# A change to a kernel

A Trainium2 kernel in raw Bass. Each change is traced through the code before it is run; then its result is given, and at the end why.

## The inputs

From the reference program:

~~~python
D_MODEL = 1024
BATCH = 1
SEQ = 1024
DEPTH = 1
MEM_LEN = 256
CONV_CH = D_MODEL // 4
CONV_K = 3
DIFF_HEADS = 4
DIFF_QK_DIM = D_MODEL // 16
DIFF_V_DIM = 2 * DIFF_QK_DIM
MEM_HEADS = 4
MEM_HEAD_DIM = D_MODEL // 16
DIFF_QK_TOTAL = DIFF_HEADS * 2 * DIFF_QK_DIM
DIFF_V_TOTAL = DIFF_HEADS * DIFF_V_DIM
MEM_TOTAL = MEM_HEADS * MEM_HEAD_DIM
IN_WIDTH = 3 * CONV_CH + 2 * DIFF_QK_TOTAL + DIFF_V_TOTAL + MEM_TOTAL
MIX_WIDTH = CONV_CH + DIFF_V_TOTAL + MEM_TOTAL
IN_SPLITS = (CONV_CH, 2 * CONV_CH, 3 * CONV_CH,
             3 * CONV_CH + DIFF_QK_TOTAL,
             3 * CONV_CH + 2 * DIFF_QK_TOTAL,
             3 * CONV_CH + 2 * DIFF_QK_TOTAL + DIFF_V_TOTAL)
N_BUCKETS = 32
MAX_DISTANCE = 128
Q_BLOCK = 128
N_EXPERTS = 32
TOP_K = 4
D_EXPERT = D_MODEL
SWIGLU_ALPHA = 1.702
SWIGLU_LIMIT = 7.0
EXPERT_BLOCK = 128
EPS = 1e-5
NEG = -1e30
kernel_name = "hymba_conv_diffattn_mem_moe_block"
_drawn_inputs = setup_inputs
def setup_inputs(seed: int = 0) -> dict:
    key = jax.random.key(seed)
    ks = jax.random.split(key, 20)
    f32 = jnp.float32
    L, D = DEPTH, D_MODEL
    nrm = lambda k, shape, s: jax.random.normal(k, shape, f32) * s
    gain = lambda k, shape: 1.0 + 0.01 * jax.random.normal(k, shape, f32)
    return {
        "x": jax.random.normal(ks[0], (BATCH, SEQ, D), f32),
        "mem": jax.random.normal(ks[1], (BATCH, MEM_LEN, D), f32),
        "rel_bias": nrm(ks[2], (N_BUCKETS, DIFF_HEADS), 0.5),
        "attn_norm_g": gain(ks[3], (L, D)),
        "w_mix_in": nrm(ks[4], (L, D, IN_WIDTH), D ** -0.5),
        "conv_w": nrm(ks[5], (L, CONV_K, CONV_CH), CONV_K ** -0.5),
        "lambda_qk": nrm(ks[6], (L, 4, DIFF_QK_DIM), 0.1),
        "diff_subln_g": gain(ks[7], (L, DIFF_V_DIM)),
        "mem_norm_g": gain(ks[8], (L, D)),
        "w_mem_kv": nrm(ks[9], (L, D, 2 * MEM_TOTAL), D ** -0.5),
        "w_mix_out": nrm(ks[10], (L, MIX_WIDTH, D), MIX_WIDTH ** -0.5),
        "ffn_norm_g": gain(ks[11], (L, D)),
        "router_w": nrm(ks[12], (L, D, N_EXPERTS), D ** -0.5),
        "router_b": nrm(ks[13], (L, N_EXPERTS), 0.01),
        "w_gate_up": nrm(ks[14], (L, N_EXPERTS, D, 2 * D_EXPERT), D ** -0.5),
        "b_gate_up": nrm(ks[15], (L, N_EXPERTS, 2 * D_EXPERT), 0.01),
        "w_down": nrm(ks[16], (L, N_EXPERTS, D_EXPERT, D), D_EXPERT ** -0.5),
        "b_down": nrm(ks[17], (L, N_EXPERTS, D), 0.01),
        "final_norm_g": gain(ks[18], (D,)),
    }
def setup_inputs(seed=0):
    import zlib
    import numpy as np
    out = dict(_drawn_inputs(seed))
    spreads = {}
    factors = {'diff_subln_g': 19.639,
     'mem_norm_g': 23.475,
     'b_gate_up': 34.859,
     'b_down': 118.953,
     'final_norm_g': 193.134,
     'ffn_norm_g': 5.739,
     'router_b': 19.197}
    for name, (base, spread) in spreads.items():
        noise = np.random.default_rng([zlib.crc32(name.encode()), seed]).standard_normal(out[name].shape)
        drawn = base * np.exp(spread * noise) if base else spread * noise
        out[name] = __import__('jax').numpy.asarray(drawn.astype(out[name].dtype))
    for name, factor in factors.items():
        out[name] = (out[name] * factor).astype(out[name].dtype)
    return out
~~~

## The kernel

This version passes the check below. Parts that the changes do not touch are left out, as marked.

~~~python
import math
from contextlib import ExitStack
import numpy as np
import concourse.bass as bass
from concourse import mybir
f32 = mybir.dt.float32
bf16 = mybir.dt.bfloat16
i32 = mybir.dt.int32
u32 = mybir.dt.uint32
ALU = mybir.AluOpType
ACT = mybir.ActivationFunctionType
AX = mybir.AxisListType
P = 128
D = 1024
S = 1024
KD = D // P
NT = S // P
HALF = 512
MEM = 256
HEADS = 4
QK = 64
VD = 128
UW = 256
EXPERTS = 32
TOPK = 4
BUCKETS = 32
MAX_DISTANCE = 128
EPS = 1e-5
NEG = -1e30
LAM_INIT = 0.8 - 0.6 * math.exp(-0.3 * 0)
ALPHA = 1.702
LIMIT = 7.0
SCALE = QK ** -0.5
SLOTS = 12
PHASE1_SLOTS = 4
GU_UNITS = 8
DOWN_UNITS = 4
CAP = 384
BLOCKS = CAP // P
MAX_ITEMS = EXPERTS + S * TOPK // CAP
ENTRIES = MAX_ITEMS + 2
SIZES = [64, 96, 128, 160, 192, 224, 256, 320, 384]
LIST = EXPERTS * S
LIST_PAD = P
ROWS = S + P
LINE = S + P
def distance_one_hot():
    n = np.arange(S - 1, -1, -1, dtype=np.int32)
    exact = BUCKETS // 2
    nf = np.maximum(n, 1).astype(np.float32)
    large = exact + (np.log(nf / np.float32(exact)) / np.float32(math.log(MAX_DISTANCE / exact))
                     * np.float32(BUCKETS - exact)).astype(np.int32)
    bucket = np.where(n < exact, n, np.minimum(large, BUCKETS - 1))
    return (np.arange(BUCKETS)[:, None] == bucket[None, :]).astype(np.float32)
def hymba_kernel(nc, a, out):
    ctx = ExitStack()
    with ctx:
        def sb(name, shape, dt=f32):
            return ctx.enter_context(nc.sbuf_tensor(name, shape, dt))
        def sem(name):
            return ctx.enter_context(nc.semaphore(name))
        line_d = nc.dram_tensor("bias_line", (HEADS, LINE), f32, kind="Internal").ap()
        h_d = nc.dram_tensor("normed_rows", (ROWS, D), f32, kind="Internal").ap()
        acc_d = nc.dram_tensor("residual_rows", (ROWS, D), f32, kind="Internal").ap()
        list_d = nc.dram_tensor("expert_lists", (LIST + LIST_PAD, 2), f32, kind="Internal").ap()
# ... lines 66 to 68 left out
        r_bias = sb("region_bias", [P, 4096])
        r_mem = sb("region_mem", [P, 3072])
        work = sb("work", [P, 6144])
        def slot(s):
            return ring[:, s, :].rearrange("p (k c) -> p k c", k=KD)
# ... lines 74 to 86 left out
        wk = work[:, :].rearrange("p (s n) -> p s n", n=1024)
        xg = r_v[:, 0:BLOCKS * D].rearrange("p (b n) -> p b n", b=BLOCKS)
        xT = r_bias[:, 0:KD * CAP].rearrange("p (k t) -> p k t", k=KD)
        actT = r_mem[:, 0:KD * CAP].rearrange("p (k t) -> p k t", k=KD)
        flat_mix = mixT[:, :, :].rearrange("p k t -> p (k t)")
        yT = flat_mix[:, 0:KD * CAP].rearrange("p (k t) -> p k t", k=KD)
        y_rows = flat_mix[:, KD * CAP:KD * CAP + BLOCKS * D].rearrange("p (b n) -> p b n", b=BLOCKS)
# ... lines 94 to 96 left out
        ident = sb("ident", [P, P])
        tri = sb("tri", [P, P], bf16)
        ones_b = sb("ones_b", [P, P], bf16)
        vecs = sb("vecs", [30, P])
        vecT = sb("vecT", [P, 30])
        attn_g, mem_g, ffn_g = (vecT[:, 8 * n:8 * n + 8] for n in range(3))
        taps = vecT[:, 24:30]
# ... lines 104 to 137 left out
        e_rstd = sb("e_rstd", [P, NT])
        h2T = wk[:, 5, :].rearrange("p (k t) -> p k t", k=KD)
# ... lines 140 to 163 left out
        table = sb("table", [4, 64], i32)
        idx_next = sb("idx_next", [P, BLOCKS, 2])
        idx_now = sb("idx_now", [P, BLOCKS, 2])
        idx_last = sb("idx_last", [P, BLOCKS, 2])
        nothing = sb("nothing", [1, 2 * BLOCKS, 16])
        ps = ctx.enter_context(nc.psum_tensor("ps", [P, 8, 512], f32))
        names = (
# ... lines 171 to 178 left out
            "units_used", "gate_ready", "gate_read", "sig_ready", "up_ready", "up_read", "act_ready",
            "down_ready", "yT_act", "yT_dve", "xT_ps", "xT_act", "xT_dve", "idx_in", "idx_moved", "bias_now",
# ... lines 181 to 184 left out
        s_gather = [sem(f"gathered{b}") for b in range(BLOCKS)]
        s_scatter = [sem(f"scattered{b}") for b in range(BLOCKS)]
        s_yps = [sem(f"y_ps{b}") for b in range(BLOCKS)]
        s_yact = [sem(f"y_act{b}") for b in range(BLOCKS)]
        s_ydve = [sem(f"y_dve{b}") for b in range(BLOCKS)]
        s_final = [sem(f"final_in{n}") for n in range(4)]
# ... lines 191 to 233 left out
        def group_source(g):
            bank = ps[:, g % 8, :]
            kind = groups[g][1]
            if kind in ("v", "km", "vm"):
                return bank.rearrange("p (a n) -> p a n", a=2)
            return {"line": bank[0:HEADS, :], "bdn": bank[:, 0:256]}.get(kind, bank)
        NG = len(groups)
        first_of = {kind: min(g for g in range(NG) if groups[g][1] == kind) for kind in ("line", "bgu", "rev")}
        conv_ready = max(g for g in range(NG) if groups[g][0] in (0, 1, 2))
        block = ctx.enter_context(nc.Block())
        @block.sync
        def _(sp):
            x_v = a["x"][0]
            mem_v = a["mem"][0]
            def load_x(t):
                if t >= 4:
                    sp.wait_ge(s["x_turned"], t - 3)
                src = x_v[P * t:P * t + P, :] if t < NT else mem_v[P * (t - NT):P * (t - NT) + P, :]
                sp.dma_start(wk[:, t % 4, :], src).then_inc(s_x[t % 4], 16)
            def load_unit(n):
                if n >= PHASE1_SLOTS:
                    last = max(g for g in range(NG) if groups[g][0] == n - PHASE1_SLOTS)
                    sp.wait_ge(s["proj_done"], last + 1)
                sp.dma_start(slot(n % PHASE1_SLOTS), units[n]).then_inc(s_w[n % PHASE1_SLOTS], 16)
            sp.dma_start(wk[:, 0, :], x_v[0:P, :]).then_inc(s_x[0], 16)
            for n, name in enumerate(("attn_norm_g", "mem_norm_g", "ffn_norm_g")):
                sp.dma_start(vecs[8 * n:8 * n + 8, :], a[name][0].rearrange("(k p) -> k p", p=P)).then_inc(s["vecs_in"], 16)
            sp.dma_start(vecs[24:30, :], a["conv_w"][0].rearrange("t (c p) -> (t c) p", p=P)).then_inc(s["vecs_in"], 16)
            for t in range(1, 4):
# ... lines 263 to 292 left out
            for i in range(NT + 1):
# ... lines 294 to 307 left out
            def unit_source(e, u):
                if u < GU_UNITS:
                    col = D * (u % 2) + UW * (u // 2)
                    w = w_gu
                else:
                    col = UW * (u - GU_UNITS)
                    w = w_dn
                return w[:, bass.ds(e, 1), :, col:col + UW].rearrange("p e k n -> p (e k) n")
# ... lines 316 to 320 left out
            with sp.Fori(0, MAX_ITEMS) as k:
                here = sp.value_load(table[2:3, bass.ds(k + 2, 1)], min_val=0, max_val=CAP + 1)
                with sp.If(here > 0):
                    e = sp.value_load(table[0:1, bass.ds(k + 2, 1)], min_val=0, max_val=EXPERTS - 1)
                    for u in range(SLOTS):
                        sp.wait_ge(s["units_used"], k * SLOTS + (u + 1))
                        sp.dma_start(slot(u), unit_source(e, u)).then_inc(s_w[u], 16)
            for b in range(BLOCKS):
                sp.wait_ge(s_scatter[b], 16 * (MAX_ITEMS + 2))
            for t in range(NT):
                if t >= 4:
# ... lines 332 to 344 left out
        def _(pool):
# ... lines 346 to 388 left out
            def load_list(entry):
                first = pool.value_load(table[1:2, entry], min_val=0, max_val=LIST + LIST_PAD - CAP)
                pool.dma_start(idx_next[:, :, :], list_d[bass.ds(first, CAP), :].rearrange("(b p) two -> p b two", p=P))\
                    .then_inc(s["idx_in"], 16)
            def gather(entry):
                size = pool.value_load(table[2:3, entry], min_val=0, max_val=CAP + 1)
                for b in range(BLOCKS):
                    with pool.If(size > P * b + 1):
                        pool.indirect_dma_start(
                            xg[:, b, :], None, h_d[:, :],
                            bass.IndirectOffsetOnAxis(ap=idx_next.bitcast(i32)[:, b, 0:1], axis=0)).then_inc(s_gather[b], 16)
                    with pool.Else():
                        pool.dma_start(nothing[0:1, 2 * b, :], ident[0:1, 0:16]).then_inc(s_gather[b], 16)
# ... lines 402 to 406 left out
            pool.tensor_copy(idx_now[:, :, :], idx_next[:, :, :]).then_inc(s["idx_moved"], 1)
            with pool.Fori(0, MAX_ITEMS + 1) as it:
                size_now = pool.value_load(table[2:3, bass.ds(it + 1, 1)], min_val=0, max_val=CAP + 1)
                size_last = pool.value_load(table[2:3, bass.ds(it, 1)], min_val=0, max_val=CAP + 1)
                with pool.If(size_now > 0):
                    for b in range(BLOCKS):
                        pool.wait_ge(s_gather[b], it * 16 + 16)
                    pool.wait_ge(s["idx_moved"], it + 1)
                    load_list(bass.ds(it + 2, 1))
                    pool.wait_ge(s["xT_ps"], it * KD + KD)
                    pool.wait_ge(s["idx_in"], it * 16 + 32)
                    gather(bass.ds(it + 2, 1))
                for b in range(BLOCKS):
# ... lines 420 to 441 left out
                    pool.tensor_copy(idx_now[:, :, :], idx_next[:, :, :]).then_inc(s["idx_moved"], 1)
        @block.tensor
        def _(pe):
            def mm(o, l, r, first, last):
                return pe.matmul(o, l, r, start=first, stop=last)
            pe.wait_ge(s["ident_made"], 1)
            pe.wait_ge(s["vecs_in"], 64)
            pe.transpose(ps[:, 0, 0:30], vecs[:, :], ident[0:30, 0:30]).then_inc(s["vecT_ps"], 1)
            for t in range(10):
                pe.wait_ge(s["x_normed"], t + 1)
                if t == 0:
                    pe.wait_ge(s["vecT_made"], 1)
                if t in (4, 8):
                    pe.wait_ge(s["h_act"], t)
# ... lines 456 to 534 left out
            NU = NT * HEADS
# ... lines 536 to 619 left out
            pe.wait_ge(s["tab_f"], 1)
            pe.transpose(ps[0:4, 5, 0:64], table_f[:, :], ident[0:64, 0:64]).then_inc(s["tab_ps"], 1)
            pe.wait_ge(s["tab_made"], 1)
            def turn_rows(done):
                for b in range(BLOCKS):
                    pe.wait_ge(s_gather[b], done * 16 + 16)
                for k in range(KD):
                    if k >= 2:
                        pe.wait_ge(s["xT_act"] if k % 2 == 0 else s["xT_dve"], done * 4 + k // 2)
                    for b in range(BLOCKS):
                        last = pe.transpose(ps[:, 6 + k % 2, P * b:P * b + P], xg[:, b, P * k:P * k + P], ident[:, :])
                    last.then_inc(s["xT_ps"], 1)
            def up_products(it, n):
                pe.wait_ge(s["xT_act"], it * 4 + 4)
                pe.wait_ge(s["xT_dve"], it * 4 + 4)
                for j in range(KD):
                    for bank, side, read, ready in ((j % 2, 0, "gate_read", "gate_ready"), (2 + j % 2, 1, "up_read", "up_ready")):
                        u = 2 * (j // 2) + side
                        if j % 2 == 0:
                            pe.wait_ge(s_w[u], it * 16 + (80 if u < PHASE1_SLOTS else 16))
                        pe.wait_ge(s[read], it * 8 + 1 + max(j - 1, 0))
                        for k in range(KD):
                            last = mm(ps[:, bank, 0:n], slot(u)[:, k, P * (j % 2):P * (j % 2) + P], xT[:, k, 0:n], k == 0, k == KD - 1)
                        last.then_inc(s[ready], 1)
                    if j % 2:
                        pe.wait_ge(s["up_ready"], it * 8 + (j + 1))
                        pe.sem_inc(s["units_used"], 2)
            def down_products(it, n):
                pe.wait_ge(s["act_ready"], it * 8 + 9)
                for m in range(KD):
                    u = GU_UNITS + m // 2
                    if m % 2 == 0:
                        pe.wait_ge(s_w[u], it * 16 + 16)
                    pe.wait_ge(s["yT_act"] if m % 2 == 0 else s["yT_dve"], it * 4 + 1 + m // 2)
                    for k in range(KD):
                        last = mm(ps[:, 4 + m % 2, 0:n], slot(u)[:, k, P * (m % 2):P * (m % 2) + P], actT[:, k, 0:n], k == 0, k == KD - 1)
                    last.then_inc(s["down_ready"], 1)
                    if m % 2:
                        pe.wait_ge(s["down_ready"], it * 8 + (m + 1))
                        pe.sem_inc(s["units_used"], 1)
            turn_rows(0)
            with pe.Fori(0, MAX_ITEMS + 1) as it:
                size_last = pe.value_load(table[2:3, bass.ds(it, 1)], min_val=0, max_val=CAP + 1)
                kind_now = pe.value_load(table[3:4, bass.ds(it + 1, 1)], min_val=0, max_val=len(SIZES))
                for c, n in enumerate(SIZES):
                    with pe.If(kind_now == c + 1):
                        up_products(it, n)
                for b in range(BLOCKS):
                    with pe.If(size_last > P * b + 1):
                        pe.wait_ge(s["yT_act"], it * 4 + 1)
                        pe.wait_ge(s["yT_dve"], it * 4 + 1)
                        for half in range(2):
                            if b == 0:
                                pe.wait_ge(s["xT_act"] if half == 0 else s["xT_dve"], it * 4 + 4)
                            else:
                                pe.wait_ge(s_yact[b - 1] if half == 0 else s_ydve[b - 1], it + 1)
                            for m in range(4):
                                last = pe.transpose(ps[:, 6 + half, P * m:P * m + P], yT[:, 4 * half + m, P * b:P * b + P], ident[:, :])
                            last.then_inc(s_yps[b], 1)
                    with pe.Else():
                        pe.drain().then_inc(s_yps[b], 2)
                with pe.If(kind_now > 0):
                    for b in range(BLOCKS):
                        pe.wait_ge(s_yact[b], it + 1)
                        pe.wait_ge(s_ydve[b], it + 1)
                    turn_rows(it + 1)
                for c, n in enumerate(SIZES):
                    with pe.If(kind_now == c + 1):
                        down_products(it, n)
        @block.scalar
        def _(act):
# ... lines 691 to 728 left out
            NU = NT * HEADS
# ... lines 730 to 758 left out
            for i in range(NT + 1):
# ... lines 760 to 763 left out
                if i >= 1:
# ... lines 765 to 772 left out
                    for k in range(4):
                        last = act.activation(h2T[:, k, :], ps[:, 5, P * k:P * k + P], ACT.Identity, scale=ffn_g[:, k:k + 1])
                    last.then_inc(s["e_hT_act"], 1)
# ... lines 776 to 779 left out
            def xT_part(done):
                for k in range(0, KD, 2):
                    act.wait_ge(s["xT_ps"], done * 8 + (k + 1))
                    act.activation(xT[:, k, :], ps[:, 6, 0:CAP], ACT.Identity, scale=ffn_g[:, k:k + 1]).then_inc(s["xT_act"], 1)
            def gate_sigmoids(it, n):
                for j in range(KD):
                    act.wait_ge(s["gate_read"], it * 8 + 1 + (j + 1))
                    act.wait_ge(s["act_ready"], it * 8 + 1 + max(j - 1, 0))
                    act.activation(sig_b[:, j % 2, 0:n], gate_b[:, j % 2, 0:n], ACT.Sigmoid, scale=ALPHA).then_inc(s["sig_ready"], 1)
            def down_part(it, n):
                act.wait_ge(s["bias_now"], it * 2 + 2)
                for m in range(0, KD, 2):
                    act.wait_ge(s["down_ready"], it * 8 + (m + 1))
                    act.activation(yT[:, m, 0:n], ps[:, 4, 0:n], ACT.Identity, bias=b_now[:, 16 + m:17 + m]).then_inc(s["yT_act"], 1)
            xT_part(0)
            act.sem_inc(s["sig_ready"], 1)
            act.sem_inc(s["yT_act"], 1)
            with act.Fori(0, MAX_ITEMS + 1) as it:
                size_last = act.value_load(table[2:3, bass.ds(it, 1)], min_val=0, max_val=CAP + 1)
                kind_now = act.value_load(table[3:4, bass.ds(it + 1, 1)], min_val=0, max_val=len(SIZES))
                for c, n in enumerate(SIZES):
                    with act.If(kind_now == c + 1):
                        gate_sigmoids(it, n)
                for b in range(BLOCKS):
                    with act.If(size_last > P * b + 1):
                        act.wait_ge(s_yps[b], it * 2 + 1)
                        act.wait_ge(s["idx_moved"], it + 1)
                        act.wait_ge(s_scatter[b], it * 16 + 16)
                        act.activation(y_rows[:, b, 0:512], ps[:, 6, :], ACT.Copy, scale=idx_last[:, b, 1:2]).then_inc(s_yact[b], 1)
                    with act.Else():
                        act.drain().then_inc(s_yact[b], 1)
                with act.If(kind_now > 0):
                    xT_part(it + 1)
                for c, n in enumerate(SIZES):
                    with act.If(kind_now == c + 1):
                        down_part(it, n)
# ... lines 816 to 821 left out
        def _(dve):
            chain = [0]
            def link(ins):
                chain[0] += 1
                ins.then_inc(s["dve_chain"], 1)
                dve.wait_ge(s["dve_chain"], chain[0])
            dve.wait_ge(s["vecT_ps"], 1)
            dve.tensor_copy(vecT[:, :], ps[:, 0, 0:30]).then_inc(s["vecT_made"], 1)
            dve.wait_ge(s["vecT_made"], 1)
            for t in range(10):
                dve.wait_ge(s["x_std"], t + 1)
# ... lines 833 to 892 left out
            NU = NT * HEADS
# ... lines 894 to 920 left out
            def norm_heads(i):
                ov = o_all[:, i, :].rearrange("p (h n) -> p h n", h=HEADS)
                link(dve.tensor_tensor(ov, ov, o_rs[:, HEADS * i:HEADS * i + HEADS].unsqueeze(2).broadcast_to((P, HEADS, VD)), ALU.mult))
                dve.tensor_tensor(ov, ov, sub_g[:, :].unsqueeze(1).broadcast_to((P, HEADS, VD)), ALU.mult).then_inc(s["e_y"], 1)
            def ranks_read(j):
                dve.wait_ge(s["e_rank"], j + 1)
                dve.tensor_copy(place[:, :], ps[:, 4, 0:EXPERTS]).then_inc(s["e_rank_read"], 1)
                dve.wait_ge(s["e_rank_read"], j + 1)
            norm_heads(0)
            dve.wait_ge(s["consts_made"], 1)
            for i in range(NT + 2):
                if i < NT:
# ... lines 933 to 945 left out
                    dve.tensor_scalar(wk[:, 2 + i % 2, :], wk[:, i % 2, :], e_rstd[:, i:i + 1], None, ALU.mult).then_inc(s["e_xn"], 1)
# ... lines 947 to 950 left out
                    for k in range(4, 8):
                        last = dve.tensor_scalar(h2T[:, k, :], ps[:, 6, P * (k - 4):P * (k - 4) + P], ffn_g[:, k:k + 1], None, ALU.mult)
                    last.then_inc(s["e_hT_dve"], 1)
                    dve.wait_ge(s["e_log"], j + 1)
                    dve.tensor_tensor(logits[:, :], ps[:, 7, 0:EXPERTS], router_b[:, :], ALU.add).then_inc(s["e_log_read"], 1)
                    dve.wait_ge(s["e_log_read"], j + 1)
                    link(dve.max(top8[:, :], logits[:, :]))
# ... lines 958 to 1012 left out
            dve.wait_ge(s["tab_ps"], 1)
            dve.tensor_copy(table[:, :], ps[0:4, 5, 0:64]).then_inc(s["tab_made"], 1)
            dve.wait_ge(s["tab_made"], 1)
            def xT_part(done):
                for k in range(1, KD, 2):
                    dve.wait_ge(s["xT_ps"], done * 8 + (k + 1))
                    dve.tensor_scalar(xT[:, k, :], ps[:, 7, 0:CAP], ffn_g[:, k:k + 1], None, ALU.mult).then_inc(s["xT_dve"], 1)
            def activations(it, n):
                dve.wait_ge(s["bias_now"], it * 2 + 2)
                for j in range(KD + 1):
                    if j < KD:
                        g, u = gate_b[:, j % 2, 0:n], up_b[:, j % 2, 0:n]
                        dve.wait_ge(s["gate_ready"], it * 8 + (j + 1))
                        dve.wait_ge(s["sig_ready"], it * 8 + 1 + max(j - 1, 0))
                        dve.wait_ge(s["act_ready"], it * 8 + 1 + max(j - 1, 0))
                        dve.tensor_scalar(g, ps[:, j % 2, 0:n], b_now[:, j:j + 1], LIMIT, ALU.add, ALU.min).then_inc(s["gate_read"], 1)
                        dve.wait_ge(s["up_ready"], it * 8 + (j + 1))
                        dve.tensor_scalar(u, ps[:, 2 + j % 2, 0:n], b_now[:, 8 + j:9 + j], LIMIT + 1.0, ALU.add, ALU.min).then_inc(s["up_read"], 1)
                    if j >= 1:
                        m = j - 1
                        g, u, sg = gate_b[:, m % 2, 0:n], up_b[:, m % 2, 0:n], sig_b[:, m % 2, 0:n]
                        dve.wait_ge(s["sig_ready"], it * 8 + 1 + j)
                        dve.wait_ge(s["up_read"], it * 8 + 1 + j)
                        dve.tensor_tensor(sg, g, sg, ALU.mult).then_inc(s["silu"], 1)
                        dve.wait_ge(s["silu"], it * 8 + j)
                        dve.scalar_tensor_tensor(out=actT[:, m, 0:n], in0=u, scalar=1.0 - LIMIT, in1=sg, op0=ALU.max, op1=ALU.mult)\
                            .then_inc(s["act_ready"], 1)
            def down_part(it, n):
                for m in range(1, KD, 2):
                    dve.wait_ge(s["down_ready"], it * 8 + (m + 1))
                    dve.tensor_scalar(yT[:, m, 0:n], ps[:, 5, 0:n], b_now[:, 16 + m:17 + m], None, ALU.add).then_inc(s["yT_dve"], 1)
            xT_part(0)
            for name in ("gate_read", "up_read", "act_ready", "yT_dve"):
                dve.sem_inc(s[name], 1)
            with dve.Fori(0, MAX_ITEMS + 1) as it:
                size_last = dve.value_load(table[2:3, bass.ds(it, 1)], min_val=0, max_val=CAP + 1)
                kind_now = dve.value_load(table[3:4, bass.ds(it + 1, 1)], min_val=0, max_val=len(SIZES))
                with dve.If(kind_now > 0):
                    e = dve.value_load(table[0:1, bass.ds(it + 1, 1)], min_val=0, max_val=EXPERTS - 1)
                    dve.wait_ge(s["yT_act"], it * 4 + 1)
                    dve.wait_ge(s["yT_dve"], it * 4 + 1)
                    dve.tensor_copy(b_now[:, 0:16], bguT[:, bass.ds(e, 1), :].rearrange("p e m -> p (e m)")).then_inc(s["bias_now"], 1)
                    dve.tensor_copy(b_now[:, 16:24], bdnT[:, bass.ds(e, 1), :].rearrange("p e m -> p (e m)")).then_inc(s["bias_now"], 1)
                for c, n in enumerate(SIZES):
                    with dve.If(kind_now == c + 1):
                        activations(it, n)
                for b in range(BLOCKS):
                    with dve.If(size_last > P * b + 1):
                        dve.wait_ge(s_yps[b], it * 2 + 2)
                        dve.wait_ge(s["idx_moved"], it + 1)
                        dve.wait_ge(s_scatter[b], it * 16 + 16)
                        dve.tensor_scalar(y_rows[:, b, 512:1024], ps[:, 7, :], idx_last[:, b, 1:2], None, ALU.mult).then_inc(s_ydve[b], 1)
                    with dve.Else():
                        dve.drain().then_inc(s_ydve[b], 1)
                with dve.If(kind_now > 0):
                    xT_part(it + 1)
                for c, n in enumerate(SIZES):
                    with dve.If(kind_now == c + 1):
                        down_part(it, n)
# ... lines 1072 to 1077 left out
_INS = ["x", "mem", "rel_bias", "attn_norm_g", "w_mix_in", "conv_w", "lambda_qk", "diff_subln_g", "mem_norm_g",
        "w_mem_kv", "w_mix_out", "ffn_norm_g", "router_w", "router_b", "w_gate_up", "b_gate_up", "w_down", "b_down",
        "final_norm_g"]
def kernel(**inputs):
# ... lines 1082 to 1088 left out
    for key, value in arrays.items():
        aps[key[3:]] = nc.dram_tensor(key, value.shape, mybir.dt.from_np(value.dtype), kind="ExternalInput").ap()
    out = nc.dram_tensor("out_rows", (1, S, D), f32, kind="ExternalOutput").ap()
# ... lines 1092 to 1095 left out
~~~

## The check

Each version is built for the chip and then run in the instruction-level simulator with its race detector on. The run must end, and the outputs must be finite and agree with the reference within bounds. A version can fail by a data race, a semaphore race, a deadlock, NaN or inf, wrong values, a read of memory that it has not written, or a refusal by the build. The simulator fills memory that was never written with NaN and refuses most reads of bytes that still belong to an earlier tile.

## Change 1, to the kernel above

~~~diff
--- before.py
+++ after.py
@@ -39,7 +39,7 @@
 BLOCKS = CAP // P
 MAX_ITEMS = EXPERTS + S * TOPK // CAP
 ENTRIES = MAX_ITEMS + 2
-SIZES = [64, 96, 128, 160, 192, 224, 256, 320, 384]
+SIZES = [128, 160, 192, 224, 256, 320, 384]
 LIST = EXPERTS * S
 LIST_PAD = P
 ROWS = S + P
@@ -97,10 +97,11 @@
         ident = sb("ident", [P, P])
         tri = sb("tri", [P, P], bf16)
         ones_b = sb("ones_b", [P, P], bf16)
-        vecs = sb("vecs", [30, P])
-        vecT = sb("vecT", [P, 30])
-        attn_g, mem_g, ffn_g = (vecT[:, 8 * n:8 * n + 8] for n in range(3))
-        taps = vecT[:, 24:30]
+        vecs = sb("vecs", [22, P])
+        vecT = sb("vecT", [P, 22])
+        attn_g, mem_g = (vecT[:, 8 * n:8 * n + 8] for n in range(2))
+        ffn_g = r_bias[:, 0:D]
+        taps = vecT[:, 16:22]
         lam_in = r_mem[:, 0:4 * QK]
         lam = sb("lam", [P, 8])
         sub_g = sb("sub_g", [P, VD])
@@ -176,8 +177,8 @@
             "e_y", "e_oT", "e_oT_act", "e_mix", "e_x2", "e_x2_sq", "e_xn", "e_hT", "e_hT_act", "e_hT_dve",
             "e_log", "e_log_read", "e_chosen", "e_exp", "e_rank", "e_rank_read", "e_dest", "x2_out", "xn_out0",
             "listed", "lam_exp", "pool_waited", "silu", "xn_out1", "listed_f", "tab_f", "tab_ps", "tab_made",
-            "units_used", "gate_ready", "gate_read", "sig_ready", "up_ready", "up_read", "act_ready",
-            "down_ready", "yT_act", "yT_dve", "xT_ps", "xT_act", "xT_dve", "idx_in", "idx_moved", "bias_now",
+            "gain_in", "gate_ready", "gate_read", "sig_ready", "up_ready", "up_read", "act_ready",
+            "down_ready", "yT_act", "yT_dve", "idx_in", "idx_moved", "bias_now",
         )
         s = {n: sem(n) for n in names}
         s_x = [sem(f"x_in{n}") for n in range(4)]
@@ -187,6 +188,9 @@
         s_yps = [sem(f"y_ps{b}") for b in range(BLOCKS)]
         s_yact = [sem(f"y_act{b}") for b in range(BLOCKS)]
         s_ydve = [sem(f"y_dve{b}") for b in range(BLOCKS)]
+        s_xps = [sem(f"x_ps{b}") for b in range(BLOCKS)]
+        s_xact = [sem(f"x_act{b}") for b in range(BLOCKS)]
+        s_xdve = [sem(f"x_dve{b}") for b in range(BLOCKS)]
         s_final = [sem(f"final_in{n}") for n in range(4)]
         s_fout = [sem(f"final_out{n}") for n in range(4)]
         s_gf = sem("final_gain_in")
@@ -240,6 +244,15 @@
         NG = len(groups)
         first_of = {kind: min(g for g in range(NG) if groups[g][1] == kind) for kind in ("line", "bgu", "rev")}
         conv_ready = max(g for g in range(NG) if groups[g][0] in (0, 1, 2))
+        def for_size(eng, kind, body, low=0, high=len(SIZES)):
+            if high - low == 1:
+                body(SIZES[low])
+                return
+            mid = (low + high) // 2
+            with eng.If(kind < mid + 1):
+                for_size(eng, kind, body, low, mid)
+            with eng.Else():
+                for_size(eng, kind, body, mid, high)
         block = ctx.enter_context(nc.Block())
         @block.sync
         def _(sp):
@@ -256,9 +269,9 @@
                     sp.wait_ge(s["proj_done"], last + 1)
                 sp.dma_start(slot(n % PHASE1_SLOTS), units[n]).then_inc(s_w[n % PHASE1_SLOTS], 16)
             sp.dma_start(wk[:, 0, :], x_v[0:P, :]).then_inc(s_x[0], 16)
-            for n, name in enumerate(("attn_norm_g", "mem_norm_g", "ffn_norm_g")):
+            for n, name in enumerate(("attn_norm_g", "mem_norm_g")):
                 sp.dma_start(vecs[8 * n:8 * n + 8, :], a[name][0].rearrange("(k p) -> k p", p=P)).then_inc(s["vecs_in"], 16)
-            sp.dma_start(vecs[24:30, :], a["conv_w"][0].rearrange("t (c p) -> (t c) p", p=P)).then_inc(s["vecs_in"], 16)
+            sp.dma_start(vecs[16:22, :], a["conv_w"][0].rearrange("t (c p) -> (t c) p", p=P)).then_inc(s["vecs_in"], 16)
             for t in range(1, 4):
                 load_x(t)
             load_unit(0)
@@ -290,6 +303,7 @@
                 load_unit(n)
             sp.wait_ge(s["ds_diff"], NT * HEADS)
             sp.wait_ge(s["ds_av"], NT * HEADS)
+            sp.dma_start(ffn_g, a["ffn_norm_g"][0].partition_broadcast(P)).then_inc(s["gain_in"], 16)
             for i in range(NT + 1):
                 if i < NT:
                     if i >= 2:
@@ -323,7 +337,10 @@
                 with sp.If(here > 0):
                     e = sp.value_load(table[0:1, bass.ds(k + 2, 1)], min_val=0, max_val=EXPERTS - 1)
                     for u in range(SLOTS):
-                        sp.wait_ge(s["units_used"], k * SLOTS + (u + 1))
+                        if u < GU_UNITS:
+                            sp.wait_ge(s["gate_ready"] if u % 2 == 0 else s["up_ready"], k * 8 + (2 * (u // 2) + 2))
+                        else:
+                            sp.wait_ge(s["down_ready"], k * 8 + (2 * (u - GU_UNITS) + 2))
                         sp.dma_start(slot(u), unit_source(e, u)).then_inc(s_w[u], 16)
             for b in range(BLOCKS):
                 sp.wait_ge(s_scatter[b], 16 * (MAX_ITEMS + 2))
@@ -413,7 +430,8 @@
                         pool.wait_ge(s_gather[b], it * 16 + 16)
                     pool.wait_ge(s["idx_moved"], it + 1)
                     load_list(bass.ds(it + 2, 1))
-                    pool.wait_ge(s["xT_ps"], it * KD + KD)
+                    for b in range(BLOCKS):
+                        pool.wait_ge(s_xps[b], it * 2 + 2)
                     pool.wait_ge(s["idx_in"], it * 16 + 32)
                     gather(bass.ds(it + 2, 1))
                 for b in range(BLOCKS):
@@ -445,8 +463,8 @@
             def mm(o, l, r, first, last):
                 return pe.matmul(o, l, r, start=first, stop=last)
             pe.wait_ge(s["ident_made"], 1)
-            pe.wait_ge(s["vecs_in"], 64)
-            pe.transpose(ps[:, 0, 0:30], vecs[:, :], ident[0:30, 0:30]).then_inc(s["vecT_ps"], 1)
+            pe.wait_ge(s["vecs_in"], 48)
+            pe.transpose(ps[:, 0, 0:22], vecs[:, :], ident[0:22, 0:22]).then_inc(s["vecT_ps"], 1)
             for t in range(10):
                 pe.wait_ge(s["x_normed"], t + 1)
                 if t == 0:
@@ -620,18 +638,48 @@
             pe.wait_ge(s["tab_f"], 1)
             pe.transpose(ps[0:4, 5, 0:64], table_f[:, :], ident[0:64, 0:64]).then_inc(s["tab_ps"], 1)
             pe.wait_ge(s["tab_made"], 1)
-            def turn_rows(done):
+            def turn_x(done, size):
                 for b in range(BLOCKS):
-                    pe.wait_ge(s_gather[b], done * 16 + 16)
-                for k in range(KD):
-                    if k >= 2:
-                        pe.wait_ge(s["xT_act"] if k % 2 == 0 else s["xT_dve"], done * 4 + k // 2)
-                    for b in range(BLOCKS):
-                        last = pe.transpose(ps[:, 6 + k % 2, P * b:P * b + P], xg[:, b, P * k:P * k + P], ident[:, :])
-                    last.then_inc(s["xT_ps"], 1)
+                    with pe.If(size > P * b + 1):
+                        pe.wait_ge(s_gather[b], done * 16 + 16)
+                        bank = 4 if b % 2 == 0 else 6
+                        if b == 2:
+                            pe.wait_ge(s_xact[0], done + 1)
+                            pe.wait_ge(s_xdve[0], done + 1)
+                        elif not isinstance(done, int):
+                            for c in ((1,) if b == 0 else (0, 2)):
+                                pe.wait_ge(s_yact[c], done)
+                                pe.wait_ge(s_ydve[c], done)
+                        for half in range(2):
+                            for k in range(4):
+                                last = pe.transpose(ps[:, bank + half, P * k:P * k + P],
+                                                    xg[:, b, HALF * half + P * k:HALF * half + P * k + P], ident[:, :])
+                            last.then_inc(s_xps[b], 1)
+                    with pe.Else():
+                        pe.sem_inc(s_xps[b], 2)
+            def turn_y(it, size):
+                for b in range(BLOCKS):
+                    with pe.If(size > P * b + 1):
+                        bank = 6 if b % 2 == 0 else 4
+                        if b == 0:
+                            pe.wait_ge(s["yT_act"], it * 4 + 1)
+                            pe.wait_ge(s["yT_dve"], it * 4 + 1)
+                            for c in range(BLOCKS):
+                                pe.wait_ge(s_xact[c], it + 1)
+                                pe.wait_ge(s_xdve[c], it + 1)
+                        if b == 2:
+                            pe.wait_ge(s_yact[0], it + 1)
+                            pe.wait_ge(s_ydve[0], it + 1)
+                        for half in range(2):
+                            for m in range(4):
+                                last = pe.transpose(ps[:, bank + half, P * m:P * m + P], yT[:, 4 * half + m, P * b:P * b + P], ident[:, :])
+                            last.then_inc(s_yps[b], 1)
+                    with pe.Else():
+                        pe.sem_inc(s_yps[b], 2)
             def up_products(it, n):
-                pe.wait_ge(s["xT_act"], it * 4 + 4)
-                pe.wait_ge(s["xT_dve"], it * 4 + 4)
+                for b in range(-(-n // P)):
+                    pe.wait_ge(s_xact[b], it + 1)
+                    pe.wait_ge(s_xdve[b], it + 1)
                 for j in range(KD):
                     for bank, side, read, ready in ((j % 2, 0, "gate_read", "gate_ready"), (2 + j % 2, 1, "up_read", "up_ready")):
                         u = 2 * (j // 2) + side
@@ -641,51 +689,37 @@
                         for k in range(KD):
                             last = mm(ps[:, bank, 0:n], slot(u)[:, k, P * (j % 2):P * (j % 2) + P], xT[:, k, 0:n], k == 0, k == KD - 1)
                         last.then_inc(s[ready], 1)
-                    if j % 2:
-                        pe.wait_ge(s["up_ready"], it * 8 + (j + 1))
-                        pe.sem_inc(s["units_used"], 2)
             def down_products(it, n):
-                pe.wait_ge(s["act_ready"], it * 8 + 9)
+                for c in range(BLOCKS):
+                    pe.wait_ge(s_xact[c], it + 2)
+                    pe.wait_ge(s_xdve[c], it + 2)
+                    pe.wait_ge(s_yact[c], it + 1)
+                    pe.wait_ge(s_ydve[c], it + 1)
                 for m in range(KD):
                     u = GU_UNITS + m // 2
                     if m % 2 == 0:
                         pe.wait_ge(s_w[u], it * 16 + 16)
                     pe.wait_ge(s["yT_act"] if m % 2 == 0 else s["yT_dve"], it * 4 + 1 + m // 2)
                     for k in range(KD):
+                        if m == 0 and k in (0, 6, 7):
+                            pe.wait_ge(s["act_ready"], it * 8 + 1 + (6 if k == 0 else k + 1))
                         last = mm(ps[:, 4 + m % 2, 0:n], slot(u)[:, k, P * (m % 2):P * (m % 2) + P], actT[:, k, 0:n], k == 0, k == KD - 1)
                     last.then_inc(s["down_ready"], 1)
-                    if m % 2:
-                        pe.wait_ge(s["down_ready"], it * 8 + (m + 1))
-                        pe.sem_inc(s["units_used"], 1)
-            turn_rows(0)
+            size_first = pe.value_load(table[2:3, 1:2], min_val=0, max_val=CAP + 1)
+            turn_x(0, size_first)
             with pe.Fori(0, MAX_ITEMS + 1) as it:
                 size_last = pe.value_load(table[2:3, bass.ds(it, 1)], min_val=0, max_val=CAP + 1)
+                size_next = pe.value_load(table[2:3, bass.ds(it + 2, 1)], min_val=0, max_val=CAP + 1)
                 kind_now = pe.value_load(table[3:4, bass.ds(it + 1, 1)], min_val=0, max_val=len(SIZES))
-                for c, n in enumerate(SIZES):
-                    with pe.If(kind_now == c + 1):
-                        up_products(it, n)
-                for b in range(BLOCKS):
-                    with pe.If(size_last > P * b + 1):
-                        pe.wait_ge(s["yT_act"], it * 4 + 1)
-                        pe.wait_ge(s["yT_dve"], it * 4 + 1)
-                        for half in range(2):
-                            if b == 0:
-                                pe.wait_ge(s["xT_act"] if half == 0 else s["xT_dve"], it * 4 + 4)
-                            else:
-                                pe.wait_ge(s_yact[b - 1] if half == 0 else s_ydve[b - 1], it + 1)
-                            for m in range(4):
-                                last = pe.transpose(ps[:, 6 + half, P * m:P * m + P], yT[:, 4 * half + m, P * b:P * b + P], ident[:, :])
-                            last.then_inc(s_yps[b], 1)
-                    with pe.Else():
-                        pe.drain().then_inc(s_yps[b], 2)
+                def item(n):
+                    up_products(it, n)
+                    turn_y(it, size_last)
+                    turn_x(it + 1, size_next)
+                    down_products(it, n)
                 with pe.If(kind_now > 0):
-                    for b in range(BLOCKS):
-                        pe.wait_ge(s_yact[b], it + 1)
-                        pe.wait_ge(s_ydve[b], it + 1)
-                    turn_rows(it + 1)
-                for c, n in enumerate(SIZES):
-                    with pe.If(kind_now == c + 1):
-                        down_products(it, n)
+                    for_size(pe, kind_now, item)
+                with pe.Else():
+                    turn_y(it, size_last)
         @block.scalar
         def _(act):
             act.wait_ge(s["ident_made"], 2)
@@ -770,17 +804,29 @@
                     act.wait_ge(s["e_hT"], j + 1)
                     if j >= 1:
                         act.wait_ge(s["e_log"], j)
-                    for k in range(4):
-                        last = act.activation(h2T[:, k, :], ps[:, 5, P * k:P * k + P], ACT.Identity, scale=ffn_g[:, k:k + 1])
-                    last.then_inc(s["e_hT_act"], 1)
+                    act.activation(h2T[:, 0:4, :], ps[:, 5, :].rearrange("p (k t) -> p k t", t=P), ACT.Copy).then_inc(s["e_hT_act"], 1)
                     act.wait_ge(s["e_chosen"], j + 1)
                     act.activation(top_exp[:, :], top8[:, 0:TOPK], ACT.Exp, bias=top_neg[:, :], accum_out=top_sum[:, :]).then_inc(s["e_exp"], 1)
             act.preload_act_table(ACT.Sigmoid)
             act.wait_ge(s["tab_made"], 1)
-            def xT_part(done):
-                for k in range(0, KD, 2):
-                    act.wait_ge(s["xT_ps"], done * 8 + (k + 1))
-                    act.activation(xT[:, k, :], ps[:, 6, 0:CAP], ACT.Identity, scale=ffn_g[:, k:k + 1]).then_inc(s["xT_act"], 1)
+            def read_x(done, size):
+                for b in range(BLOCKS):
+                    with act.If(size > P * b + 1):
+                        act.wait_ge(s_xps[b], done * 2 + 1)
+                        act.activation(xT[:, 0:4, P * b:P * b + P], ps[:, 4 if b % 2 == 0 else 6, :].rearrange("p (k t) -> p k t", t=P),
+                                       ACT.Copy).then_inc(s_xact[b], 1)
+                    with act.Else():
+                        act.sem_inc(s_xact[b], 1)
+            def read_y(it, size):
+                for b in range(BLOCKS):
+                    with act.If(size > P * b + 1):
+                        act.wait_ge(s_yps[b], it * 2 + 1)
+                        act.wait_ge(s["idx_moved"], it + 1)
+                        act.wait_ge(s_scatter[b], it * 16 + 16)
+                        act.activation(y_rows[:, b, 0:512], ps[:, 6 if b % 2 == 0 else 4, :], ACT.Copy, scale=idx_last[:, b, 1:2])\
+                            .then_inc(s_yact[b], 1)
+                    with act.Else():
+                        act.sem_inc(s_yact[b], 1)
             def gate_sigmoids(it, n):
                 for j in range(KD):
                     act.wait_ge(s["gate_read"], it * 8 + 1 + (j + 1))
@@ -791,28 +837,23 @@
                 for m in range(0, KD, 2):
                     act.wait_ge(s["down_ready"], it * 8 + (m + 1))
                     act.activation(yT[:, m, 0:n], ps[:, 4, 0:n], ACT.Identity, bias=b_now[:, 16 + m:17 + m]).then_inc(s["yT_act"], 1)
-            xT_part(0)
+            size_first = act.value_load(table[2:3, 1:2], min_val=0, max_val=CAP + 1)
+            read_x(0, size_first)
             act.sem_inc(s["sig_ready"], 1)
             act.sem_inc(s["yT_act"], 1)
             with act.Fori(0, MAX_ITEMS + 1) as it:
                 size_last = act.value_load(table[2:3, bass.ds(it, 1)], min_val=0, max_val=CAP + 1)
+                size_next = act.value_load(table[2:3, bass.ds(it + 2, 1)], min_val=0, max_val=CAP + 1)
                 kind_now = act.value_load(table[3:4, bass.ds(it + 1, 1)], min_val=0, max_val=len(SIZES))
-                for c, n in enumerate(SIZES):
-                    with act.If(kind_now == c + 1):
-                        gate_sigmoids(it, n)
-                for b in range(BLOCKS):
-                    with act.If(size_last > P * b + 1):
-                        act.wait_ge(s_yps[b], it * 2 + 1)
-                        act.wait_ge(s["idx_moved"], it + 1)
-                        act.wait_ge(s_scatter[b], it * 16 + 16)
-                        act.activation(y_rows[:, b, 0:512], ps[:, 6, :], ACT.Copy, scale=idx_last[:, b, 1:2]).then_inc(s_yact[b], 1)
-                    with act.Else():
-                        act.drain().then_inc(s_yact[b], 1)
+                def item(n):
+                    gate_sigmoids(it, n)
+                    read_y(it, size_last)
+                    read_x(it + 1, size_next)
+                    down_part(it, n)
                 with act.If(kind_now > 0):
-                    xT_part(it + 1)
-                for c, n in enumerate(SIZES):
-                    with act.If(kind_now == c + 1):
-                        down_part(it, n)
+                    for_size(act, kind_now, item)
+                with act.Else():
+                    read_y(it, size_last)
             for t in range(NT):
                 act.wait_ge(s_final[t % 4], 16 * (t // 4 + 1))
                 act.activation(wk[:, 4, :], wk[:, t % 4, :], ACT.Square, accum_out=e_ssq[:, t:t + 1]).then_inc(s["act_chain"], 1)
@@ -826,7 +867,7 @@
                 ins.then_inc(s["dve_chain"], 1)
                 dve.wait_ge(s["dve_chain"], chain[0])
             dve.wait_ge(s["vecT_ps"], 1)
-            dve.tensor_copy(vecT[:, :], ps[:, 0, 0:30]).then_inc(s["vecT_made"], 1)
+            dve.tensor_copy(vecT[:, :], ps[:, 0, 0:22]).then_inc(s["vecT_made"], 1)
             dve.wait_ge(s["vecT_made"], 1)
             for t in range(10):
                 dve.wait_ge(s["x_std"], t + 1)
@@ -943,14 +984,15 @@
                         dve.wait_ge(s[f"xn_out{i % 2}"], 16 * (i // 2))
                         dve.wait_ge(s["e_hT"], i - 1)
                     dve.wait_ge(s["e_x2"], 2 * i + 2)
-                    dve.tensor_scalar(wk[:, 2 + i % 2, :], wk[:, i % 2, :], e_rstd[:, i:i + 1], None, ALU.mult).then_inc(s["e_xn"], 1)
+                    if i == 0:
+                        dve.wait_ge(s["gain_in"], 16)
+                    dve.scalar_tensor_tensor(out=wk[:, 2 + i % 2, :], in0=wk[:, i % 2, :], scalar=e_rstd[:, i:i + 1], in1=ffn_g,
+                                             op0=ALU.mult, op1=ALU.mult).then_inc(s["e_xn"], 1)
                     j = i
                     dve.wait_ge(s["e_hT"], j + 1)
                     if j >= 1:
                         dve.wait_ge(s["e_log"], j)
-                    for k in range(4, 8):
-                        last = dve.tensor_scalar(h2T[:, k, :], ps[:, 6, P * (k - 4):P * (k - 4) + P], ffn_g[:, k:k + 1], None, ALU.mult)
-                    last.then_inc(s["e_hT_dve"], 1)
+                    dve.tensor_copy(h2T[:, 4:8, :], ps[:, 6, :].rearrange("p (k t) -> p k t", t=P)).then_inc(s["e_hT_dve"], 1)
                     dve.wait_ge(s["e_log"], j + 1)
                     dve.tensor_tensor(logits[:, :], ps[:, 7, 0:EXPERTS], router_b[:, :], ALU.add).then_inc(s["e_log_read"], 1)
                     dve.wait_ge(s["e_log_read"], j + 1)
@@ -1013,10 +1055,24 @@
             dve.wait_ge(s["tab_ps"], 1)
             dve.tensor_copy(table[:, :], ps[0:4, 5, 0:64]).then_inc(s["tab_made"], 1)
             dve.wait_ge(s["tab_made"], 1)
-            def xT_part(done):
-                for k in range(1, KD, 2):
-                    dve.wait_ge(s["xT_ps"], done * 8 + (k + 1))
-                    dve.tensor_scalar(xT[:, k, :], ps[:, 7, 0:CAP], ffn_g[:, k:k + 1], None, ALU.mult).then_inc(s["xT_dve"], 1)
+            def read_x(done, size):
+                for b in range(BLOCKS):
+                    with dve.If(size > P * b + 1):
+                        dve.wait_ge(s_xps[b], done * 2 + 2)
+                        dve.tensor_copy(xT[:, 4:8, P * b:P * b + P], ps[:, 5 if b % 2 == 0 else 7, :].rearrange("p (k t) -> p k t", t=P))\
+                            .then_inc(s_xdve[b], 1)
+                    with dve.Else():
+                        dve.sem_inc(s_xdve[b], 1)
+            def read_y(it, size):
+                for b in range(BLOCKS):
+                    with dve.If(size > P * b + 1):
+                        dve.wait_ge(s_yps[b], it * 2 + 2)
+                        dve.wait_ge(s["idx_moved"], it + 1)
+                        dve.wait_ge(s_scatter[b], it * 16 + 16)
+                        dve.tensor_scalar(y_rows[:, b, 512:1024], ps[:, 7 if b % 2 == 0 else 5, :], idx_last[:, b, 1:2], None, ALU.mult)\
+                            .then_inc(s_ydve[b], 1)
+                    with dve.Else():
+                        dve.sem_inc(s_ydve[b], 1)
             def activations(it, n):
                 dve.wait_ge(s["bias_now"], it * 2 + 2)
                 for j in range(KD + 1):
@@ -1041,34 +1097,28 @@
                 for m in range(1, KD, 2):
                     dve.wait_ge(s["down_ready"], it * 8 + (m + 1))
                     dve.tensor_scalar(yT[:, m, 0:n], ps[:, 5, 0:n], b_now[:, 16 + m:17 + m], None, ALU.add).then_inc(s["yT_dve"], 1)
-            xT_part(0)
+            size_first = dve.value_load(table[2:3, 1:2], min_val=0, max_val=CAP + 1)
+            read_x(0, size_first)
             for name in ("gate_read", "up_read", "act_ready", "yT_dve"):
                 dve.sem_inc(s[name], 1)
             with dve.Fori(0, MAX_ITEMS + 1) as it:
                 size_last = dve.value_load(table[2:3, bass.ds(it, 1)], min_val=0, max_val=CAP + 1)
+                size_next = dve.value_load(table[2:3, bass.ds(it + 2, 1)], min_val=0, max_val=CAP + 1)
                 kind_now = dve.value_load(table[3:4, bass.ds(it + 1, 1)], min_val=0, max_val=len(SIZES))
+                e = dve.value_load(table[0:1, bass.ds(it + 1, 1)], min_val=0, max_val=EXPERTS - 1)
+                def item(n):
+                    activations(it, n)
+                    read_y(it, size_last)
+                    read_x(it + 1, size_next)
+                    down_part(it, n)
                 with dve.If(kind_now > 0):
-                    e = dve.value_load(table[0:1, bass.ds(it + 1, 1)], min_val=0, max_val=EXPERTS - 1)
                     dve.wait_ge(s["yT_act"], it * 4 + 1)
                     dve.wait_ge(s["yT_dve"], it * 4 + 1)
                     dve.tensor_copy(b_now[:, 0:16], bguT[:, bass.ds(e, 1), :].rearrange("p e m -> p (e m)")).then_inc(s["bias_now"], 1)
                     dve.tensor_copy(b_now[:, 16:24], bdnT[:, bass.ds(e, 1), :].rearrange("p e m -> p (e m)")).then_inc(s["bias_now"], 1)
-                for c, n in enumerate(SIZES):
-                    with dve.If(kind_now == c + 1):
-                        activations(it, n)
-                for b in range(BLOCKS):
-                    with dve.If(size_last > P * b + 1):
-                        dve.wait_ge(s_yps[b], it * 2 + 2)
-                        dve.wait_ge(s["idx_moved"], it + 1)
-                        dve.wait_ge(s_scatter[b], it * 16 + 16)
-                        dve.tensor_scalar(y_rows[:, b, 512:1024], ps[:, 7, :], idx_last[:, b, 1:2], None, ALU.mult).then_inc(s_ydve[b], 1)
-                    with dve.Else():
-                        dve.drain().then_inc(s_ydve[b], 1)
-                with dve.If(kind_now > 0):
-                    xT_part(it + 1)
-                for c, n in enumerate(SIZES):
-                    with dve.If(kind_now == c + 1):
-                        down_part(it, n)
+                    for_size(dve, kind_now, item)
+                with dve.Else():
+                    read_y(it, size_last)
             dve.wait_ge(s_gf, 16)
             for t in range(NT):
                 dve.wait_ge(s_fsq, t + 1)
~~~

### Trace

1. Inventory of the diff, in order.
   - `SIZES` drops 64 and 96, leaving seven.
   - `vecs`/`vecT` shrink to 22; `ffn_g` becomes `r_bias[:, 0:1024]`; `taps` become columns 16:22.
   - `units_used`, `xT_ps`, `xT_act` and `xT_dve` go; `gain_in`, `s_xps`, `s_xact` and `s_xdve` come.
   - `for_size` makes a binary tree of Ifs.
   - SP: two gains, taps at row 16, a gain broadcast, slot waits on `gate_ready`/`up_ready`/`down_ready`.
   - Pool: `gather` now waits on `s_xps`.
   - PE: 22-column turn, `turn_x`, `turn_y`, per-block waits, a merged `item`, an Else with `turn_y` alone.
   - ACT and DVE: plain h2T copies, gain folded into `e_xn`, `read_x`, `read_y`, merged `item`; `drain().then_inc` replaced by `sem_inc`.

2. Vectors. Three DMAs raise `vecs_in` to 48, which PE awaits. Rows 0:8, 8:16 and 16:22 fill all 22, and the identity is 22x22. The views match these rows.

3. Gain. Is `r_bias` free when the broadcast lands? SP first waits `ds_diff` and `ds_av` at 32, the end of attention as printed. Other tenants of the region are in unprinted lines. DVE waits `gain_in` 16 before the first `in1=ffn_g`; both inputs are SBUF fp32 from partition 0. `xT` overlays `ffn_g`, but it is written only after `s_xps`, which PE raises after `tab_made`, behind DVE's last gain use. The stored rows now carry the gain, so unscaled copies into h2T and xT give the same values.

4. Slots. Slot 0 serves gate j=0,1; SP waits `gate_ready >= 8k+2`, raised by the last matmul of j=1. Slot 7 waits `up_ready >= 8k+8`; slot 11 waits `down_ready >= 8k+8`. These are increments on the matmuls themselves, so completion is implied.

5. Sizes. With 150 tokens, n=160 and `up_products` waits ceil(160/128)=2 blocks. Block 1 is turned when `size > 129`. A block skipped by gather is skipped by `turn_x` under the same test. Columns of yT beyond n hold old finite mixT or earlier y data, as before. How kind is computed from `SIZES` is unprinted.

6. PSUM. x uses 4/5, 6/7, 4/5; y uses 6/7, 4/5, 6/7; down uses 4/5. `turn_y` b=0 waits yT at 4it+1 (previous down drained) and all `s_xact`, `s_xdve` at it+1. y b=2 waits y block 0. `turn_x(it+1)` b=0 waits y block 1 at it+1; b=1 waits y blocks 0 and 2; b=2 waits x block 0 at it+2. Down waits every x at it+2 and every y at it+1. Each bank reuse has its reader awaited.

7. actT. `act_ready` starts at 1. Down k=0 waits 8it+7 (columns 0 to 5), k=6 waits 8it+8, k=7 waits 8it+9. Each count matches its column. The rewriting of actT is held by DVE's `yT_act`/`yT_dve` at 4it+1.

8. Deadlock. PE runs up, turn_y, turn_x, down; ACT and DVE run the same order. `turn_x(it+1)` needs the gather pool issues after `s_xps >= 2it+2`, raised by `turn_x(it)`. Pool does this before its scatter part. No cycle appears in the printed lines.

9. DVE's `e` load is now outside the If, so it also loads entries with kind 0, bounded by 31. The values of unused entries are computed in unprinted lines; not settled here. `size_next` reaches column 44 of 64, inside `table`.

10. Else branches: do bare `pe.sem_inc(s_xps[b], 2)` and its kin keep order with earlier engine increments on the same semaphore? The Trainium skill (PSUM page) says a sequencer-only increment fires once earlier instructions are dispatched, not completed, while a drain waits for the engine to go idle. The replaced lines were `pe.drain().then_inc(s_yps[b], 2)`. Active trips: item it's real y turns raise `s_yps`, ACT and DVE answer with `s_yact`/`s_ydve`, and `down_products` waits all of them at it+1 before PE reaches the next `turn_y`. For `s_xps`, down waits it+2. So between active items the order is closed. On ACT and DVE, `down_part` waits `down_ready`, which follows those PE waits; also closed.

11. Trips with kind 0. Let the last real item be entry N. Trip it=N has `size_last > 1` and `kind_now == 0`, so PE takes `turn_y(N, size_last)` alone; no `down_products` follows. For b=0 the eight transposes raise `s_yps[0]` from 2N to 2N+2 at completion. With `size_last` below 258, b=2 is an Else and has no wait on `s_yact[0]`. Trip N+1 then loads registers and runs `pe.sem_inc(s_yps[0], 2)`. Nothing printed between makes PE wait for those transposes or for `s_yact[0]`.

12. Does trip N+1 exist? The loop has MAX_ITEMS+1 = 32+10+1 = 43 trips, it=0..42. 4096 assignments over 32 experts at 384 a block give roughly 32 to 36 items, so N is well below 42 and several idle trips follow.

13. Consequence. ACT in trip N waits `s_yps[0] >= 2N+1` and DVE waits `>= 2N+2`. Either the transposes or the sequencer's +2 can meet these. With the early one, ACT reads bank 6 while PE still writes it.

14. The same holds on ACT: trip N's activation of its last real block raises `s_yact[b]` on completion, and trip N+1's `act.sem_inc(s_yact[b], 1)` has no wait in between, since `read_y` with size 0 has none. DVE's `s_ydve` is alike. Pool's consumers of those are unprinted, but PE's `b == 2` wait on `s_yact[0]` in `turn_y` covers only three-block items. The old drains closed all three.

15. Could a loop back edge or If supply the order? Each engine's Fori is its own; the code prints `value_load` and branches only, which are sequencer work. The removed `units_used` code put `pe.wait_ge(s["up_ready"], ...)` before its `sem_inc`, consistent with `sem_inc` not waiting for the engine.

16. Weighing. Banks, counts and gains close in the printed lines. The fault forecast is the unordered `sem_inc` on `s_yps`, `s_yact` and `s_ydve` in the idle trips after the last item, present for any ordinary routing; a detector of semaphore order should meet it before any bank conflict it could allow. The unguarded `e` load is a lesser, unsettled risk.

Verdict before the run: it fails with a semaphore race (chance of passing: 22 in 100).

### Result

The version failed with a semaphore race.

~~~text
SemaphoreRace: PE (I-5719) increments semaphore 203:y_ps1 from 66 to 68 and is not ordered after Activation (I-7583)'s wait for it >= 65, which can be met by PE (I-5713) (incremented it to 65) and also by this update: on hardware the wait may pass after either.
~~~

## Trying a fix

Steps 11 and 14 found it. PE's Else `sem_inc` takes `s_yps[1]` from 66 to 68 in trip 33, unordered after I-5713's increment to 65, which Activation awaits in trip 32. Drains must complete earlier work first; `s_yact` and `s_ydve` need them too. The x increments follow `down_products` waits.

~~~diff
--- before.py
+++ after.py
@@ -676,5 +676,5 @@
                             last.then_inc(s_yps[b], 1)
                     with pe.Else():
-                        pe.sem_inc(s_yps[b], 2)
+                        pe.drain().then_inc(s_yps[b], 2)
             def up_products(it, n):
                 for b in range(-(-n // P)):
@@ -827,5 +827,5 @@
                             .then_inc(s_yact[b], 1)
                     with act.Else():
-                        act.sem_inc(s_yact[b], 1)
+                        act.drain().then_inc(s_yact[b], 1)
             def gate_sigmoids(it, n):
                 for j in range(KD):
@@ -1073,5 +1073,5 @@
                             .then_inc(s_ydve[b], 1)
                     with dve.Else():
-                        dve.sem_inc(s_ydve[b], 1)
+                        dve.drain().then_inc(s_ydve[b], 1)
             def activations(it, n):
                 dve.wait_ge(s["bias_now"], it * 2 + 2)
~~~

Each drain increment comes after the earlier real increment of the same engine, so it is ordered after what the pending wait counted. Counts stay at 2, 1 and 1, and these drains on PE, ACT and DVE wait on no semaphore, so no cycle is added. The x increments stay bare because active trips order them. The main risk is a second fault after trip 33, in the unprinted scatter or final lines, or wrong values from the moved gain. Chance of passing: 85 in 100.

The patched version passed the check.

The pass confirms the cure: each drain increment follows the engine's earlier increments. It adds more order than needed, since the Elses also run in active trips, where the `down_products` waits already closed it, and it gives up the change's bare increments on all three y semaphores. The `s_yact` and `s_ydve` hunks were not tested alone, and Pool's consumers are unprinted. In trip 0 the x Elses of `turn_x(1)` and `read_x(1)` come before any `down_products`; there the `s_xact` and `s_xdve` waits in `up_products` order them, not the waits that the try names. The patched version was not run on a chip.

## Why change 1 failed

For a wait for at least a count, an increment that it did not count is safe when ordered after the wait or after the increments it counted; the bare +2 was neither. The Trainium skill's PSUM page supplies the order that decides this: a sequencer increment waits only for dispatch, a drain for an idle engine. The replaced drains protected these lines.

On a chip, by that page, ACT or DVE might read a bank that PE is still writing.

The trace in hindsight. The forecast was right. Steps 10 to 13 decided it: the removed drain, the idle trip without `down_products`, and the unordered +2. Step 11 works on `s_yps[0]`, while the message names `y_ps1`; the pattern is the same: a real turn in trip 32, a bare +2 in trip 33, and no wait of PE between them on that block's `s_yact` or `s_ydve`. Step 12's "roughly 32 to 36 items" was an estimate; the wait for 65 puts N at 32. Step 14's second fault, the same pattern on `s_yact` and `s_ydve`, is gone from the patched version, which drains there too; no message names it, and Pool's waits are unprinted. The doubts over the unguarded `e` load (step 9) and the region's other tenants (step 3) rested on left-out lines; the patched version keeps both, which settles them for the simulator alone.

To carry over. When a drain with an increment becomes a bare `sem_inc`, check in every branch, idle trailing loop trips included, that the bare increment is ordered after the earlier engine increments that any wait on that semaphore counts, or after that wait; a wait on the same engine or a chain through other engines can supply the order.
